# A change to a kernel

A Trainium2 kernel in raw Bass. Each change is traced through the code before it is run; then its result is given, and at the end why.

## The inputs

From the reference program:

~~~python
D_MODEL = 2048
BATCH = 1
SEQ = 512
DEPTH = 1
DEC_BATCH = 8
DEC_SEQ = 8
PAST_LEN = 2048
PAGE_SIZE = 128
D_MIX = D_MODEL
W_A = D_MIX // 2
W_B = D_MIX - W_A
HD_A = 128
H_A = W_A // HD_A
CHUNK = 128
H_B = 8
DV_B = W_B // H_B
DH_B = DV_B // 2
D_IN = 2 * W_A + 3 * W_B
D_FF = (11 * D_MODEL) // 4
CONV_W = 3
Q_BLOCK = 128
EPS = 1e-6
SPARE_NUM = 5
SPARE_DEN = 4
kernel_name = 'hymba_gmlp_diffattn_convffn_step'
_drawn_inputs = setup_inputs
def setup_inputs(seed: int = 0) -> dict:
    key = jax.random.key(seed)
    ks = jax.random.split(key, 26)
    n_pages = PAST_LEN // PAGE_SIZE
    n_phys = (DEC_BATCH * n_pages * SPARE_NUM) // SPARE_DEN
    f32 = jnp.float32
    nrm = lambda k, shape, s: jax.random.normal(k, shape, f32) * s
    gain = lambda k, n: 1.0 + 0.05 * jax.random.normal(k, (DEPTH, n), f32)
    perm = jax.random.permutation(ks[5], n_phys)[:DEC_BATCH * n_pages]
    return {
        'x_prompt': nrm(ks[0], (BATCH, SEQ, D_MODEL), 1.0),
        'x_sample': nrm(ks[1], (DEC_BATCH, DEC_SEQ, D_MODEL), 1.0),
        'cache_k': nrm(ks[2], (DEPTH, n_phys, PAGE_SIZE, H_B, DV_B), 1.0),
        'cache_v': nrm(ks[3], (DEPTH, n_phys, PAGE_SIZE, H_B, DV_B), 1.0),
        'state_conv': nrm(ks[4], (DEPTH, DEC_BATCH, CONV_W - 1, 2 * D_FF), 1.0),
        'page_table': perm.reshape(DEC_BATCH, n_pages).astype(jnp.int32),
        'g_pre_mix': gain(ks[6], D_MODEL),
        'w_in': nrm(ks[7], (DEPTH, D_MODEL, D_IN), D_MODEL ** -0.5),
        'g_v_a': 1.0 + 0.05 * jax.random.normal(ks[8], (DEPTH, H_A, HD_A), f32),
        'w_s': nrm(ks[9], (DEPTH, H_A, CHUNK, CHUNK), CHUNK ** -0.5),
        'b_s': 1.0 + 0.1 * jax.random.normal(ks[10], (DEPTH, H_A, CHUNK), f32),
        'lam_q1': nrm(ks[11], (DEPTH, DH_B), 0.1),
        'lam_k1': nrm(ks[12], (DEPTH, DH_B), 0.1),
        'lam_q2': nrm(ks[13], (DEPTH, DH_B), 0.1),
        'lam_k2': nrm(ks[14], (DEPTH, DH_B), 0.1),
        'g_subln': gain(ks[15], DV_B),
        'w_out': nrm(ks[16], (DEPTH, D_MIX, D_MODEL), D_MIX ** -0.5),
        'g_post_mix': gain(ks[17], D_MODEL),
        'g_pre_ffn': gain(ks[18], D_MODEL),
        'w_up': nrm(ks[19], (DEPTH, D_MODEL, 2 * D_FF), D_MODEL ** -0.5),
        'w_conv': nrm(ks[20], (DEPTH, CONV_W, 2 * D_FF), CONV_W ** -0.5),
        'b_conv': nrm(ks[21], (DEPTH, 2 * D_FF), 0.02),
        'w_down': nrm(ks[22], (DEPTH, D_FF, D_MODEL), D_FF ** -0.5),
        'g_post_ffn': gain(ks[23], D_MODEL),
    }
def setup_inputs(seed=0):
    import zlib
    import numpy as np
    out = dict(_drawn_inputs(seed))
    spreads = {}
    factors = {'b_conv': 3.502}
    for name, (base, spread) in spreads.items():
        noise = np.random.default_rng([zlib.crc32(name.encode()), seed]).standard_normal(out[name].shape)
        drawn = base * np.exp(spread * noise) if base else spread * noise
        out[name] = __import__('jax').numpy.asarray(drawn.astype(out[name].dtype))
    for name, factor in factors.items():
        out[name] = (out[name] * factor).astype(out[name].dtype)
    return out
~~~

## The kernel

This version passes the check below. Parts that the changes do not touch are left out, as marked.

~~~python
import numpy as np
import concourse.bass as bass
from concourse import mybir
P = 128
ALU = mybir.AluOpType
ACT = mybir.ActivationFunctionType
AX = mybir.AxisListType
F32 = mybir.dt.float32
F32R = mybir.dt.float32r
I32 = mybir.dt.int32
D = 2048
SEQ = 512
DB, DT = 8, 8
NS = DB * DT
T = SEQ + NS
TH = T // 2
KD = D // P
# ... lines 18 to 23 left out
KF = FF // P
GRP = 4
ROUNDS = KF // GRP
# ... lines 27 to 32 left out
HL = 4
U_QK, U_V, U_HEADS, U_OUT, U_FFN = 0, 8, 12, 44, 76
IN0, IN1 = 2, 11
HK = KD // 2
OPS = 7
SLOTS = 3
A11, A12, A21, A22 = range(4)
O_A11, O_S1, O_S3, O_S2, O_A12, O_A22, O_S4 = range(OPS)
B12 = OPS
OP_ORDER = (O_A11, O_S1, O_S3, O_S2, O_A12, O_A22, O_S4)
EDGE_ORDER = (O_A11, O_S1, O_A12, O_S3, O_S2, O_A22, O_S4)
FORMS = (O_A11, O_A12, B12, O_S4, O_S1, O_S3, O_S2, O_A22)
# ... lines 45 to 51 stand in the diff
IN_OPS = OPS * IN_N
UP0 = 2
UP_RING = 4 + OPS * (KF - UP0)
UP_OPS = IN_OPS + 4 + UP_RING
PLAIN = (A11, A21, A12, A22)
X_ADDS = KD // 2 - 1
T_MADE = (O_S1, O_S3, O_S2, O_A22)
T_FORM = {O_S1: 0, O_S3: 1, O_S2: 2, O_A22: 3}
X_PARTS = ((0, 2), (2, 4), (4, 8), (8, 12), (12, 16))
# ... lines 61 to 72 left out
def row_of(u):
    return u if u < U_V else u + IN_UNITS
def up_unit(p, role):
    if p == 0:
        return U_FFN + (0, 2, 1, 3)[role]
    return U_FFN + 4 + 24 * ((p - 1) // GRP) + 4 * ((p - 1) % GRP) + (0, 1, 2, 3)[role]
def ops_of(n):
    return EDGE_ORDER if n == KF - 1 else OP_ORDER
def seq(n, o):
    return 4 + OPS * (n - UP0) + ops_of(n).index(o)
def at(n, o):
# ... lines 84 to 101 stand in the diff
    def __init__(self, eng, sem, base, per=0, j=0):
        self.eng, self.sem, self.base, self.per, self.j, self.c = eng, sem, base, per, j, 0
# ... lines 104 to 109 left out
def build(nc, xT, wstream, kpages, vpages, state, ptab, consts, lams, wsT, wblk, bs,
          y_out, k_out, v_out, vs_out, va_out, hist_out):
    zq_d = nc.dram_tensor("zq_d", (H, P, T), F32, kind="Internal").ap()
    qs_d = nc.dram_tensor("qs_d", (P, DB, H * 32), F32, kind="Internal").ap()
# ... lines 114 to 119 stand in the diff
        size = int(np.prod(shape[1:])) * 4
        size = (size + 31) // 32 * 32
        if at is None:
            off = top[0]
            top[0] += size
        else:
            off = at[0]
            at[0] += size
            at[1] = max(at[1], at[0])
        return nc.alloc_sbuf_tensor_at(name, shape, dt, offset=off)
    xh_at = top[0]
    xh = sb("xh", [P, KD, T], F32R)
    xl = sb("xl", [P, KD, T], F32R)
# ... lines 133 to 214 left out
        return nc.alloc_sbuf_tensor_at(name, [P, UNIT], dt, offset=w_at + q * UNIT * 4)
    ua = [unit_at(f"ua{q}", (5, 7, 9, 6)[q], F32) for q in range(4)]
    uh = [unit_at(f"uh{q}", (0, 1, 4)[q], F32R) for q in range(SLOTS)]
    ul = [unit_at(f"ul{q}", (2, 3, 8)[q], F32R) for q in range(SLOTS)]
# ... lines 219 to 246 left out
    st = sb("st", [P, 2 * KF, 16], at=f)
    hs = sb("hs", [P, 2 * KF, 18], at=f)
# ... lines 249 to 256 stand in the diff
    accl = sb("accl", [P, T], at=t_)
    for z in (a, b, b2, c, d, f, g, t_):
        assert z[1] <= TOP, z
    pb = nc.alloc_psum_tensor("pb", [P, 8, 512], F32)
# ... lines 261 to 266 left out
    x_landed = [sem(f"rows_landed{i}") for i in range(len(X_PARTS))]
    r_landed = x_landed[:4]
# ... lines 269 to 276 left out
    t_sum, t_hid, t_lod = (sem(x) for x in ("x_form_sum", "x_form_hi", "x_form_lo"))
# ... lines 278 to 294 left out
    u_landed = [sem(f"unit_landed{q}") for q in range(4)]
    u_half = sem("first_half_used")
    u_hi, u_lo, u_sum, u_used = (sem(x) for x in ("unit_hi", "unit_lo", "unit_sum", "unit_used"))
    f_scaled, f_raw, f_hi, f_lo = (sem(x) for x in ("ffn_scaled", "ffn_sums", "ffn_hi", "ffn_lo"))
    st_landed, st_in, hist_cp, ub_zero = (sem(x) for x in ("state_landed", "state_in", "hist_out", "ub_zero"))
    p1_done, u2_done, u3_done, c11_done, c12_done, c21_done, c22_done = (sem(x) for x in (
        "p1_copied", "u2_done", "u3_done", "c11_done", "c12_done", "c21_done", "c22_done"))
    tap2, tap1, cv_done, gelu_done, gv_done = (sem(x) for x in (
        "tap2_done", "tap1_done", "conv_done", "gelu_done", "gv_done"))
    g_stored = [sem(f"g_stored{i}") for i in range(2)]
# ... lines 305 to 310 stand in the diff
    def halves(ap):
        return ap.rearrange("p (c n) -> p c n", c=2)
    def w_load(base, c, per=0, j=0, eng=None):
# ... lines 314 to 316 left out
        off = row_of(u + 5) * P + (per * P * j if per else 0)
        slot = (c + 5) % RAW
        eng.dma_start(wraw[:, slot, :], wstream[bass.ds(off, P), :]).then_inc(w_landed[slot], 16)
    def w_split_hi(base, c, per=0, j=0):
# ... lines 321 to 323 left out
        sc.activation(wh[:, c % HL, :], wraw[:, c % RAW, :], ACT.Copy).then_inc(w_hi, 1)
    def w_split_lo(base, c, per=0, j=0):
        pl.wait_ge(w_hi, base + c + 5 + (per * j if per else 0))
        pl.tensor_tensor(wl[:, c % HL, :], wraw[:, c % RAW, :], wh[:, c % HL, :].bitcast(F32),
                         ALU.subtract).then_inc(w_lo, 1)
    def unit_mm(bank, base, c, hi, lo, k0, nk, first, last, col=0, per=0, j=0, k_sem=None):
        te.wait_ge(w_lo, base + c + 1 + (per * j if per else 0))
        slot = c % HL
        for kt in range(nk):
            if k_sem is not None:
                te.wait_ge(k_sem, k0 + kt + 1)
            whk = wh[:, slot, col + kt * P:col + (kt + 1) * P]
            wlk = wl[:, slot, col + kt * P:col + (kt + 1) * P]
# ... lines 337 to 343 left out
    def tile_mm(bank, base, c, per=0, j=0, k_sem=None):
        unit_mm(bank, base, c, xh, xl, 0, 8, True, False, per=per, j=j, k_sem=k_sem).then_inc(w_used, 1)
# ... lines 346 to 348 left out
    def tile_out(bank):
        return pb[:, bank:bank + 2, 0:TH]
# ... lines 351 to 365 left out
    def wait_past(eng, sem_, n):
        if type(n) is not int or n > 0:
            eng.wait_ge(sem_, n)
    def add2(eng, out, in0, in1, op=ALU.add):
        return eng.tensor_tensor(out, in0, in1, op)
    def bank(n, o):
        return 4 * (n % 2) + (0, 1, 2, 3, 0, 2, 1)[o]
    def prod(n, o):
# ... lines 374 to 379 stand in the diff
        return ap.rearrange("p (b n) -> p b n", b=DB)
# ... lines 381 to 403 left out
    def _(sp):
# ... lines 405 to 409 left out
        for q, (k0, k1) in enumerate(X_PARTS):
# ... lines 411 to 529 left out
        def out_load(u):
            wait_past(sp, w_lo, out_before(u) + 1)
            row = row_of(u if u < U_FFN else u - 2 * KD)
# ... lines 533 to 547 left out
        def up_load(p, role):
            u = row_of(up_unit(p, role))
            raw = ua if p else za
# ... lines 551 to 568 left out
        def g_store(n):
            sp.wait_ge(gv_done, n + 1)
            sp.dma_start(g_d[n:n + 1].rearrange("a p n -> (a p) n"), gv[n % 2][:]).then_inc(g_stored[n % 2], 16)
        for role in PLAIN:
            sp.wait_ge(u_lo, plain_at(role) + 1)
# ... lines 574 to 577 left out
        for n in range(UP0, KF):
            if n + 1 < KF:
                sp.wait_ge(u_lo, at(n, O_S1) + 1)
                up_load(n + 1, A21)
            g_store(n - 1 if n > UP0 else 0)
            if n + 1 < KF:
                sp.wait_ge(u_sum, 4 * IN_N + 4 * (n - UP0 + 1))
                up_load(n + 1, A11)
                sp.wait_ge(u_lo, at(n, O_A22) + 1)
                up_load(n + 1, A22)
                sp.wait_ge(u_lo, at(n, O_S4) + 1)
# ... lines 589 to 649 stand in the diff
    @block.scalar
    def _(act):
        def first_split_hi(u):
            act.wait_ge(w_landed[u % RAW], 16 * (u // RAW + 1))
            sc.activation(wh[:, u, :], wraw[:, u % RAW, :], ACT.Copy).then_inc(w_hi, 1)
# ... lines 655 to 667 left out
        for q, (k0, k1) in enumerate(X_PARTS):
            act.wait_ge(x_landed[q], 16)
# ... lines 670 to 705 left out
        def t_split_hi(o):
            act.wait_ge(t_sum, 4 if o in (O_S1, O_S3) else 8)
            for c_ in range(2):
                k0, k1 = 4 * c_, 4 * c_ + 4
# ... lines 710 to 1005 left out
        o_ = ops_of(UP0)
# ... lines 1007 to 1022 left out
        for n in range(UP0 + 1, KF):
# ... lines 1024 to 1034 left out
                p1_copy(n)
            gelu(n - 1)
# ... lines 1037 to 1090 stand in the diff
                    y_square(half, k)
        root(1, 2, 7)
    @block.gpsimd
    def _(pool):
        pl.memset(ones[:], 1.0).then_inc(ready, 1)
        pl.memset(ident[:], 0.0).then_inc(pool_c, 1)
        pool.wait_ge(pool_c, 1)
        pl.affine_select(out=ident[:], in_=ident[:], compare_op=ALU.not_equal, fill=1.0, base=0,
                         pattern=[[-1, P]], channel_multiplier=1).then_inc(ready, 1)
        pool.wait_ge(w_hi, 1)
        pl.tensor_tensor(wl[:, 0, :], wraw[:, 0, :], wh[:, 0, :].bitcast(F32), ALU.subtract).then_inc(w_lo, 1)
        pool.wait_ge(w_hi, 2)
        pl.tensor_tensor(wl[:, 1, :], wraw[:, 1, :], wh[:, 1, :].bitcast(F32), ALU.subtract).then_inc(w_lo, 1)
        for u in range(2, 4):
            pool.wait_ge(w_hi, u + 1)
            pl.tensor_tensor(wl[:, u, :], wraw[:, u % RAW, :], wh[:, u, :].bitcast(F32),
                             ALU.subtract).then_inc(w_lo, 1)
        pl.memset(qst[0][:], 0.0)
        pl.memset(qst[1][:], 0.0).then_inc(pool_c, 1)
# ... lines 1110 to 1122 left out
        pl.affine_select(out=maskd[:], in_=maskd[:], compare_op=ALU.is_ge, fill=NEG, base=0,
                         pattern=[[-1, P]], channel_multiplier=1).then_inc(ready, 1)
# ... lines 1125 to 1142 left out
        for u in range(U_OUT + 4, U_FFN):
            pool.wait_ge(w_hi, u + 1)
            pl.tensor_tensor(wl[:, u % HL, :], out_raw(u), wh[:, u % HL, :].bitcast(F32),
                             ALU.subtract).then_inc(w_lo, 1)
# ... lines 1147 to 1151 left out
        def hist_new(n, t):
            pool.wait_ge(c22_done, IN_N + n + 1)
            if t:
                pool.wait_ge(c21_done, IN_N + n + 1)
            else:
                pool.wait_ge(c12_done, IN_N + n + 1)
            f_ = n + KF * t
            pl.tensor_copy(hs[:, f_, 0:2], ubs[n % 2][t][:, SEQ:SEQ + 2])
            pl.tensor_copy(hs[:, f_, 2:18].rearrange("p (b n) -> p b n", b=DB),
                           by_seq(ubs[n % 2][t][:, 2 + SEQ:UB])[:, :, DT:DT + 2]).then_inc(hist_cp, 1)
        pool.wait_ge(st_landed, 16)
        for n in range(KF - 1):
            hist(n, 1)
            hist(n, 0)
            hist_new(n, 1)
# ... lines 1167 to 1181 stand in the diff
        ch = Chain(dve, dve_c, 0)
        ch.link(v.tensor_scalar(gsub[:], cs[:, C_SUB:C_SUB + 1], 1.0 - LAM_INIT, None, ALU.mult))
        def add_x_squares(k0, k1):
            for k in range(k0, k1):
                dve.wait_ge(x_sq, 2 * k + 2)
                wait_past(dve, x_acc, k - 1)
                v.tensor_tensor(acc0[:], acc0[:], sq0[:, k % 2, :, :], ALU.add).then_inc(x_acc, 1)
        for q, (k0, k1) in enumerate(X_PARTS):
            dve.wait_ge(x_landed[q], 16)
# ... lines 1191 to 1603 left out
        for c_ in range(2):
            fill_lo(O_A11, c_)
        out_acc(1, 13)
        for c_ in range(2):
# ... lines 1608 to 1619 left out
        for c_ in range(2):
# ... lines 1621 to 1623 left out
        for c_ in range(2):
# ... lines 1625 to 1724 left out
        o_ = ops_of(UP0)
# ... lines 1726 to 1747 left out
        for n in range(UP0 + 1, KF):
# ... lines 1749 to 1767 left out
            unit_lo(n, o_[5])
# ... lines 1769 to 1781 stand in the diff
        conv(KF - 1, 1)
        conv(KF - 1, 0)
        gate(KF - 1)
        def add_squares(half, k):
            cols = slice(TH * half, TH * (half + 1))
            dve.wait_ge(y_sq, KD + KD * half + k + 1)
            if k == 0:
                v.tensor_copy(accl[:, cols], sql[:, 0, cols]).then_inc(y_acc, 1)
# ... lines 1790 to 1809 stand in the diff
            for q in range(k, k + 2):
                v.tensor_tensor(y[:, q, cols], y[:, q, cols], R[:, cols], ALU.mult).then_inc(y_tmp, 1)
            for q in range(k, k + 2):
                dve.wait_ge(y_tmp, KD * half + q + 1)
# ... lines 1814 to 1833 stand in the diff
                    y_two(0, 2 * (m - 3))
# ... lines 1835 to 1838 left out
    def _(pe):
# ... lines 1840 to 1849 left out
        unit_mm(4, U_QK, 4, xh, xl, 0, 8, True, False).then_inc(w_used, 1)
        sum_squares(6, (x_acc, X_ADDS, acc0[:, 0, :]), (x_acc, X_ADDS, acc0[:, 1, :]))
        unit_mm(4, U_QK, 5, xh, xl, 8, 8, False, True).then_inc(w_used, 1)
        pe.wait_ge(sq_root, 1)
        tile_mm(6, U_QK, 6)
        def in_op(n, o):
# ... lines 1856 to 1886 left out
            opens, again = o in (O_A11, O_S1, O_S3, O_S2), o in (O_A12, O_A22, O_S4)
            for k in range(HK):
                whk, wlk = h_[:, k * P:(k + 1) * P], l_[:, k * P:(k + 1) * P]
                if o in T_FORM:
# ... lines 1891 to 1893 left out
                    xhk, xlk = t_hi[:, f_, k, :], t_lo[:, f_, k, :]
                else:
                    kk, half = {O_A11: (k, 0), O_A12: (HK + k, 0), O_S4: (HK + k, 1)}[o]
# ... lines 1897 to 2144 left out
        for role in (A11, A21, A12, A22):
            first_op(role, 1)
        pe.wait_ge(sq_root, 5)
        def up_op(n, o):
# ... lines 2149 to 2169 left out
            opens, again = o in (O_A11, O_S1, O_S3, O_S2), o in (O_A12, O_A22, O_S4)
            for k in range(HK):
                if n == UP0 and k % 4 == 0:
                    pe.wait_ge(f_lo, 2 * FORMS.index(o) + k // 4 + 1)
                whk, wlk = h_[:, k * P:(k + 1) * P], l_[:, k * P:(k + 1) * P]
                xhk, xlk = reg[o][:, 0, k, :], reg[o][:, 1, k, :]
# ... lines 2176 to 2178 left out
            m.then_inc(u_used, 1)
        def plain_op(role):
            q = PLAIN.index(role)
            pe.wait_ge(u_lo, plain_at(role) + 1)
            first = role in (A11, A21)
            for half in range(2):
                form = ((O_A11, B12) if first else (O_A12, O_S4))[half]
                out = prod(1, ((O_A12, O_S4) if role in (A11, A12) else (O_A22, O_S2))[half])
                for k in range(HK):
                    whk, wlk = uh[q % SLOTS][:, k * P:(k + 1) * P], ul[q % SLOTS][:, k * P:(k + 1) * P]
                    xhk, xlk = reg[form][:, 0, k, :], reg[form][:, 1, k, :]
                    te.matmul(out, whk, xhk, start=first and k == 0, stop=False)
                    te.matmul(out, whk, xlk, start=False, stop=False)
                    m = te.matmul(out, wlk, xhk, start=False, stop=not first and k == HK - 1)
            m.then_inc(u_used, 1)
        for role in PLAIN:
            plain_op(role)
# ... lines 2196 to 2233 stand in the diff
_OUTS = [((P, KD, T), "y"), ((H, P, T), "k"), ((H, 4, P, P), "v"), ((NS, H, P), "vs"), ((NS, H, P), "va"),
         ((P, 2 * KF, 18), "hist")]
def _tiles(w):
    return w.reshape(w.shape[0] // P, P, w.shape[1] // P, P).transpose(2, 0, 1, 3)
def _units(tiles):
    n = tiles.shape[0]
# ... lines 2240 to 2256 left out
def kernel(**inputs):
# ... lines 2258 to 2265 left out
    row = np.arange(P)
# ... lines 2267 to 2289 left out
    for shape, name in _OUTS:
# ... lines 2291 to 2303 left out
~~~

## The check

Each version is built for the chip and then run in the instruction-level simulator with its race detector on. The run must end, and the outputs must be finite and agree with the reference within bounds. A version can fail by a data race, a semaphore race, a deadlock, NaN or inf, wrong values, a read of memory that it has not written, or a refusal by the build. The simulator fills memory that was never written with NaN and refuses most reads of bytes that still belong to an earlier tile.

## Change 1, to the kernel above

~~~diff
--- before.py
+++ after.py
@@ -45,7 +45,13 @@
 FIRST_USE = ((0, A11), (0, A12), (0, A21), (0, A22), (1, A11), (1, A21), (1, A12), (1, A22))
 U_END = U_FFN + 2 * KD
 U_WIDE = U_OUT + 6
-DN_GROUPS = ((0, 4, None), (4, 7, None), (7, 11, 0), (7, 11, 1))
+HM = KD // 2
+MID0, LAST0 = 4, 7
+MP = GRP // 2 * (LAST0 - MID0)
+MW = MP * P
+N_FIRST = HM * MID0
+N_MID = OPS * HM
+LAST_PARTS = ((0, 7), (7, 10), (10, 13), (13, 16))
 IN_UNITS = 4 * (IN1 - IN0)
 UNITS = U_FFN + 2 * 2 * KF + KF * KD // 8 + IN_UNITS
 IN_N = IN1 - IN0
@@ -84,18 +90,29 @@
     return IN_OPS + 4 + seq(n, o)
 def plain_at(role):
     return IN_OPS + 4 + PLAIN.index(role)
-DN_ORDER = [(g, mm, r) for g, (r0, r1, _) in enumerate(DN_GROUPS) for mm in range(KD // 2) for r in range(r0, r1)]
+FIRST_ORDER = [(mm, r) for mm in range(HM) for r in range(MID0)]
+LAST_ORDER = ([(0, mm, r) for r in range(LAST0, ROUNDS) for mm in range(2)]
+              + [(0, mm, r) for mm in range(2, HM) for r in range(LAST0, ROUNDS)]
+              + [(1, mm, r) for mm in range(HM) for r in range(LAST0, ROUNDS)])
 DN_RAW = (A21, A11, A22, A12)
+MID_AT = UP_OPS + N_FIRST
+LAST_AT = MID_AT + N_MID
+def mid_order(m):
+    return EDGE_ORDER if m == HM - 1 else OP_ORDER
+def mid_at(m, o):
+    return MID_AT + OPS * m + mid_order(m).index(o)
+def last_slot(k):
+    return (k + KD - 7) % KD
 def in_order(n):
     return EDGE_ORDER if n == IN0 else OP_ORDER
 def in_seq(n, o):
     return OPS * (n - IN0) + in_order(n).index(o)
-def dn_slot(q):
-    return (UP_RING + q) % SLOTS
-def dn_last(g, mm):
-    return max(q for q, (a, b, _) in enumerate(DN_ORDER) if (a, b) == (g, mm))
-def g_place(r):
-    return next((g, r - r0) for g, (r0, r1, _) in enumerate(DN_GROUPS) if r0 <= r < r1)
+def ring(at_):
+    return (at_ - IN_OPS - 4) % SLOTS
+def first_last(mm):
+    return UP_OPS + GRP * mm + GRP - 1
+def last_last(half, mm):
+    return LAST_AT + max(p for p, (a, b, _) in enumerate(LAST_ORDER) if (a, b) == (half, mm))
 def down_unit(r, mm):
     return U_FFN + 4 + 24 * r + 16 + mm - (4 if r == ROUNDS - 1 else 0)
 class Chain:
@@ -114,6 +131,7 @@
     ks_d = nc.dram_tensor("ks_d", (P, DB, H * DT), F32, kind="Internal").ap()
     mix_d = nc.dram_tensor("mix_d", (P, KD, T), F32, kind="Internal").ap()
     h_d = nc.dram_tensor("h_d", (P, KD, T), F32, kind="Internal").ap()
+    form_d = nc.dram_tensor("form_d", (3, 2, P, MP * TH), F32, kind="Internal").ap()
     g_d = nc.dram_tensor("g_d", (KF, P, T), F32, kind="Internal").ap()
     top = [16512]
     def sb(name, shape, dt=F32, at=None):
@@ -249,8 +267,8 @@
     ubs.append([sb(f"ub{2 + i}", [P, UB], at=f) for i in range(2)])
     y = nc.alloc_sbuf_tensor_at("y", [P, KD, T], F32, offset=free0)
     g = [free0 + KD * T * 4, 0]
-    gbh = sb("gbh", [P, 12, T], F32R, at=g)
-    gbl = sb("gbl", [P, 12, T], F32R, at=g)
+    gq = nc.alloc_sbuf_tensor_at("gq", [P, 8, MP, TH], F32R, offset=g[0])
+    gq_raw = sb("gq_raw", [P, 8, MP, TH], at=g)
     t_ = [free0 + KD * T * 4, 0]
     hres = sb("hres", [P, KD, T], at=t_)
     sql = sb("sql", [P, 2, T], at=t_)
@@ -305,6 +323,7 @@
     hist_stored = sem("hist_stored")
     gd_landed = m_landed
     g_hi, g_lo = sem("g_hi"), sem("g_lo")
+    form_landed, quarter_landed, form_stored, g_sum = x_landed[0:3], x_landed[3], x_landed[4], t_sum
     dn_ready, dn_done = sem("down_ready"), sem("down_added")
     y_tmp, y_done, y_stored, ssq_mm = (sem(x) for x in ("y_scaled", "y_done", "y_stored", "ssq_mm"))
     v, sc, pl, te, sy = nc.vector, nc.scalar, nc.gpsimd, nc.tensor, nc.sync
@@ -374,6 +393,21 @@
         return pb[:, bank(n, o), 0:TH]
     def view(half_k, half_t, k0, k1):
         return mix[:, HK * half_k + k0:HK * half_k + k1, TH * half_t:TH * (half_t + 1)]
+    MID_SRC = {O_A11: A11, O_S1: A21, O_S3: A11, O_S2: A11, O_A12: A12, O_A22: A22, O_S4: A12}
+    Q_HI = {O_A11: 6, O_S1: 7, O_S3: 5, O_S2: 2}
+    Q_LO = {O_A11: 0, O_S1: 4, O_S3: 1, O_S2: 3}
+    STAGED = (O_A12, O_A22, O_S4)
+    def staged_at(o):
+        j = 3 * STAGED.index(o)
+        return [t[:, j:j + 3, :].rearrange("p k n -> p (k n)") for t in (xl, xh)]
+    def mid_form(o, i):
+        if o in Q_HI:
+            return gq[:, Q_HI[o], i, :], gq[:, Q_LO[o], i, :]
+        k = 3 * STAGED.index(o) + i // 2
+        cols = slice(TH * (i % 2), TH * (i % 2 + 1))
+        return xl[:, k, cols], xh[:, k, cols]
+    def flat(ap):
+        return ap.rearrange("p i n -> p (i n)")
     def smp_new(ap):
         return ap[:, 2 + SEQ:UB].rearrange("p (b n) -> p b n", b=DB)[:, :, 2:2 + DT]
     def by_seq(ap):
@@ -589,61 +623,120 @@
                 up_load(n + 1, A12)
             if n == UP0:
                 g_store(1)
-        def g_load(r, ap):
-            sp.dma_start(ap, g_d[GRP * r:GRP * r + GRP].rearrange("k p n -> p k n")).then_inc(gd_landed[g_place(r)[1]], 16)
-        def down_load(q):
+        def g_load(r):
+            sp.dma_start(xh[:, GRP * r:GRP * r + GRP, :].bitcast(F32), g_d[GRP * r:GRP * r + GRP].rearrange("k p n -> p k n")
+                         ).then_inc(gd_landed[r], 16)
+        def last_g_load(i):
+            k0, k1 = LAST_PARTS[i]
+            sp.dma_start(xh[:, last_slot(k0):last_slot(k0) + k1 - k0, :].bitcast(F32),
+                         g_d[GRP * LAST0 + k0:GRP * LAST0 + k1].rearrange("k p n -> p k n")).then_inc(gd_landed[i], 16)
+        def unit_load(q, r, mm):
+            u = row_of(down_unit(r, mm))
+            sp.dma_start(ua[DN_RAW[q % 4]][:], wstream[u * P:(u + 1) * P, :]).then_inc(u_landed[DN_RAW[q % 4]], 16)
+        def first_unit_load(q):
             if q >= 4:
                 sp.wait_ge(u_lo, UP_OPS + q - 3)
             elif DN_RAW[q] == A11:
                 sp.wait_ge(u_sum, 4 * IN_N + 4 * (KF - UP0))
             else:
                 sp.wait_ge(u_lo, at(KF - 1, {A21: O_S1, A22: O_A22, A12: O_S4}[DN_RAW[q]]) + 1)
-            _, mm, r = DN_ORDER[q]
-            u = row_of(down_unit(r, mm))
-            sp.dma_start(ua[DN_RAW[q % 4]][:], wstream[u * P:(u + 1) * P, :]).then_inc(u_landed[DN_RAW[q % 4]], 16)
+            mm, r = FIRST_ORDER[q]
+            unit_load(q, r, mm)
+        def mid_load(m, role):
+            u = row_of(down_unit(MID0, m))
+            rows = wstream[u * P:(u + 24 * (LAST0 - MID0)) * P, 2 * P * role:2 * P * (role + 1)]
+            sp.dma_start(ua[role][:, 0:MW].rearrange("p (a n) -> p a n", n=2 * P),
+                         rows.rearrange("(a b p) n -> b p a n", b=24, p=P)[0]).then_inc(u_landed[role], 16)
+        def last_unit_load(p_):
+            if p_ >= 4:
+                sp.wait_ge(u_lo, LAST_AT + p_ - 3)
+            elif DN_RAW[p_] == A11:
+                sp.wait_ge(u_sum, 4 * IN_N + 4 * (KF - UP0) + 4 * HM)
+            else:
+                sp.wait_ge(u_lo, mid_at(HM - 1, {A21: O_S1, A22: O_A22, A12: O_S4}[DN_RAW[p_]]) + 1)
+            _, mm, r = LAST_ORDER[p_]
+            unit_load(p_, r, mm)
+        def quarter_load(s_, c_, half):
+            rows = g_d[GRP * MID0:GRP * LAST0, :, TH * half:TH * (half + 1)].rearrange("(r c j) p n -> c j p r n", c=2, j=2)
+            for j in range(2):
+                sp.dma_start(gq_raw[:, s_].rearrange("p (r j) n -> p j r n", j=2)[:, j], rows[c_, j]
+                             ).then_inc(quarter_landed, 16)
+        def form_store(o, hi_, lo_):
+            for i, s_ in enumerate((hi_, lo_)):
+                sp.dma_start(form_d[STAGED.index(o), i], flat(gq[:, s_]).bitcast(F32)).then_inc(form_stored, 16)
+        def form_load(o):
+            for i, ap in enumerate(staged_at(o)):
+                sp.dma_start(ap.bitcast(F32), form_d[STAGED.index(o), i]).then_inc(form_landed[STAGED.index(o)], 16)
         sp.wait_ge(g_stored[1], 16 * 8)
         sp.wait_ge(g_stored[0], 16 * 8)
-        down_load(0)
+        first_unit_load(0)
         sp.wait_ge(u_used, at(KF - 1, O_A11) + 1)
         for r in range(2):
-            g_load(r, xh[:, GRP * r:GRP * r + GRP, :].bitcast(F32))
+            g_load(r)
         sp.wait_ge(u_used, at(KF - 1, O_A12) + 1)
         for r in range(2, 4):
-            g_load(r, xh[:, GRP * r:GRP * r + GRP, :].bitcast(F32))
-        down_load(1)
-        down_load(2)
-        down_load(3)
+            g_load(r)
+        for q in range(1, 4):
+            first_unit_load(q)
         g_store(KF - 1)
         sp.wait_ge(hist_cp, 2 * KF)
         sp.dma_start(hist_out, hs[:]).then_inc(hist_stored, 16)
-        for q in range(4, 16):
-            down_load(q)
+        for q in range(4, 7):
+            first_unit_load(q)
         sp.wait_ge(g_stored[0], 16 * KF // 2)
         sp.wait_ge(g_stored[1], 16 * KF // 2)
         sp.wait_ge(hist_stored, 16)
-        for r in range(4, 7):
-            g_load(r, gbl[:, GRP * (r - 4):GRP * (r - 3), :].bitcast(F32))
-        for q in range(16, 36):
-            down_load(q)
-        sp.wait_ge(u_used, UP_OPS + 32)
-        for r in range(7, 11):
-            g_load(r, xh[:, GRP * (r - 7):GRP * (r - 6), :].bitcast(F32))
-        for q in range(36, 60):
-            down_load(q)
+        for c_ in range(2):
+            for half in range(2):
+                quarter_load(2 * c_ + half, c_, half)
+        for q in range(7, N_FIRST):
+            first_unit_load(q)
+            if q == 14:
+                sp.wait_ge(g_lo, KD + 2)
+                form_store(O_A12, 4, 6)
+                form_store(O_S4, 5, 7)
+            if q == 20:
+                sp.wait_ge(g_lo, KD + 3)
+                form_store(O_A22, 5, 2)
+        for q, role in enumerate(DN_RAW):
+            sp.wait_ge(u_lo, MID_AT - 3 + q)
+            mid_load(0, role)
+        sp.wait_ge(form_stored, 16 + 96)
+        for q, o in enumerate(STAGED):
+            sp.wait_ge(u_used, MID_AT - 3 + q)
+            form_load(o)
+        sp.wait_ge(u_used, MID_AT)
+        last_g_load(0)
+        for m in range(HM - 1):
+            sp.wait_ge(u_lo, mid_at(m, O_S1) + 1)
+            mid_load(m + 1, A21)
+            sp.wait_ge(u_sum, 4 * IN_N + 4 * (KF - UP0) + 4 * m + 4)
+            mid_load(m + 1, A11)
+            sp.wait_ge(u_lo, mid_at(m, O_A22) + 1)
+            mid_load(m + 1, A22)
+            sp.wait_ge(u_lo, mid_at(m, O_S4) + 1)
+            mid_load(m + 1, A12)
+        last_unit_load(0)
+        sp.wait_ge(u_used, mid_at(HM - 1, O_A12) + 1)
+        last_g_load(1)
+        for p_ in range(1, 4):
+            last_unit_load(p_)
+        sp.wait_ge(u_used, mid_at(HM - 1, O_A22) + 1)
+        last_g_load(2)
+        sp.wait_ge(u_used, LAST_AT)
+        last_g_load(3)
         def y_store(half, k):
             sp.wait_ge(y_done, KD * half + k + 2)
             sp.dma_start(y_out[:, k:k + 2, TH * half:TH * (half + 1)], y[:, k:k + 2, TH * half:TH * (half + 1)]
                          ).then_inc(y_stored, 16)
-        for q in range(60, len(DN_ORDER)):
-            down_load(q)
-            if q == 63:
-                sp.wait_ge(u_used, UP_OPS + 56)
-            if q in (64, 70, 76, 82):
-                i = (q - 64) // 6
+        for p_ in range(4, len(LAST_ORDER)):
+            last_unit_load(p_)
+            if p_ in (8, 14, 20, 26):
+                i = (p_ - 8) // 6
                 sp.wait_ge(h_stored[i], 32)
                 sp.dma_start(hres[:, 4 * i:4 * i + 4, :], h_d[:, 4 * i:4 * i + 4, :]).then_inc(r_landed[i], 16)
-            if q >= 112:
-                y_store(0, 2 * (q - 112))
+            if p_ >= 56:
+                y_store(0, 2 * (p_ - 56))
         for k in range(0, KD, 2):
             y_store(1, k)
         sp.wait_ge(y_stored, 16 * KD)
@@ -1037,54 +1130,89 @@
             unit_hi(n, o_[4])
             unit_hi(n, o_[5])
             unit_hi(n, o_[6])
-        def down_hi(q):
-            act.wait_ge(u_landed[DN_RAW[q % 4]], 16 * IN_N + 16 * (KF + q // 4 + 1))
-            if q >= SLOTS:
-                act.wait_ge(u_used, UP_OPS + q - SLOTS + 1)
+        def ring_hi(at_, raw):
+            act.wait_ge(u_used, at_ - SLOTS + 1)
+            n_ = raw.shape[-1]
+            sc.activation(uh[ring(at_)][:, 0:n_], raw, ACT.Copy).then_inc(u_hi, 1)
+        def first_hi_(q):
+            role = DN_RAW[q % 4]
+            act.wait_ge(u_landed[role], 16 * (IN_N + KF + q // 4 + 1))
+            ring_hi(UP_OPS + q, ua[role][:])
+        def mid_hi(m, o):
+            if o in (O_A11, O_A12, O_A22):
+                act.wait_ge(u_landed[{O_A11: A11, O_A12: A12, O_A22: A22}[o]], 16 * (IN_N + KF + HM + m + 1))
             else:
-                act.wait_ge(u_used, UP_OPS - SLOTS + q + 1)
-            sc.activation(uh[dn_slot(q)][:], ua[DN_RAW[q % 4]][:], ACT.Copy).then_inc(u_hi, 1)
-        def g_split_hi(grp, k):
-            past = (16, 48, 0, 0)[k // GRP]
-            act.wait_ge(gd_landed[k // GRP], past + 16 * (grp + 1 if k // GRP < 3 else 1 + grp // 2))
-            gh_, gl_ = (gbh, gbl) if grp == 1 else (xl, xh)
-            sc.activation(gh_[:, k, :], gl_[:, k, :].bitcast(F32), ACT.Copy).then_inc(g_hi, 1)
+                act.wait_ge(u_sum, 4 * IN_N + 4 * (KF - UP0) + 4 * m + {O_S3: 1, O_S1: 2, O_S2: 3, O_S4: 4}[o])
+            ring_hi(mid_at(m, o), ua[MID_SRC[o]][:, 0:MW])
+        def last_hi(p_):
+            role = DN_RAW[p_ % 4]
+            act.wait_ge(u_landed[role], 16 * (IN_N + KF + 2 * HM + p_ // 4 + 1))
+            ring_hi(LAST_AT + p_, ua[role][:])
+        def g_split_hi(k):
+            act.wait_ge(gd_landed[k // GRP], (16, 48, 0, 0)[k // GRP] + 16)
+            sc.activation(xl[:, k, :], xh[:, k, :].bitcast(F32), ACT.Copy).then_inc(g_hi, 1)
+        def last_g_hi(i):
+            k0, k1 = LAST_PARTS[i]
+            act.wait_ge(gd_landed[i], (16, 48, 0, 0)[i] + 32)
+            for k in range(k0, k1):
+                sc.activation(xl[:, last_slot(k), :], xh[:, last_slot(k), :].bitcast(F32), ACT.Copy).then_inc(g_hi, 1)
+        def quarter_hi(raw, to):
+            sc.activation(flat(gq[:, to]), flat(gq_raw[:, raw]), ACT.Copy).then_inc(g_hi, 1)
         act.wait_ge(u_used, at(KF - 1, O_S1) + 1)
         for k in range(KD):
             if k == HK:
                 act.wait_ge(u_used, at(KF - 1, O_S3) + 1)
-            g_split_hi(0, k)
+            g_split_hi(k)
             if k in (5, 7):
-                down_hi((k - 5) // 2)
+                first_hi_((k - 5) // 2)
             if k == 5:
                 c11(KF - 1)
         conv_tap2(KF - 1, 1)
         conv_tap2(KF - 1, 0)
-        down_hi(2)
+        first_hi_(2)
         gelu(KF - 1)
-        for q in range(3, 18):
-            down_hi(q)
-        for k in range(12):
-            g_split_hi(1, k)
-            down_hi(18 + k)
-        for q in range(30, 36):
-            down_hi(q)
-        for k in range(KD):
-            g_split_hi(2, k)
-            down_hi(36 + k)
-        for q in range(52, 60):
-            down_hi(q)
+        for q in range(3, N_FIRST):
+            first_hi_(q)
+            if q == 8:
+                act.wait_ge(quarter_landed, 16 + 128)
+                quarter_hi(2, 4)
+                quarter_hi(3, 5)
+            if q == 16:
+                act.wait_ge(g_sum, 8 + 4)
+                quarter_hi(2, 5)
+            if q == 18:
+                quarter_hi(0, 6)
+                quarter_hi(4, 7)
+            if q == 25:
+                act.wait_ge(form_stored, 16 + 96)
+                quarter_hi(1, 5)
+                quarter_hi(3, 2)
+        for m in range(HM):
+            for i, o in enumerate(mid_order(m)):
+                mid_hi(m, o)
+                if m == 2 and i == 3:
+                    last_g_hi(0)
+        last_hi(0)
+        last_g_hi(1)
+        last_hi(1)
+        last_hi(2)
+        last_g_hi(2)
+        last_g_hi(3)
+        last_hi(3)
         def y_square(half, k):
-            act.wait_ge(dn_done, 2 * KD + KD * half + k + 1)
+            act.wait_ge(dn_done, KD + KD * half + k + 1)
             wait_past(act, y_acc, X_ADDS + (KD - 1) * half + k - 1)
             if k < 2:
-                act.wait_ge(u_used, UP_OPS + 56)
+                act.wait_ge(u_used, LAST_AT)
             cols = slice(TH * half, TH * (half + 1))
             sc.activation(sql[:, k % 2, cols], y[:, k, cols], ACT.Square).then_inc(y_sq, 1)
+        done = 4
         for half in range(2):
-            for mm in range(KD // 2):
-                for q in range(60 + 32 * half + 4 * mm, min(64 + 32 * half + 4 * mm, len(DN_ORDER))):
-                    down_hi(q)
+            for mm in range(HM):
+                upto = min(last_last(half, mm) - LAST_AT + 5, len(LAST_ORDER))
+                for p_ in range(done, upto):
+                    last_hi(p_)
+                done = upto
                 if half and mm == 0:
                     root(0, 0, 6)
                 for k in range(2 * mm, 2 * mm + 2):
@@ -1167,15 +1295,19 @@
             hist_new(n, 0)
         hist(KF - 1, 1)
         hist(KF - 1, 0)
-        for q in range(len(DN_ORDER)):
+        def ring_lo(at_, q):
+            pool.wait_ge(u_hi, at_ + 1)
+            pl.tensor_tensor(ul[ring(at_)][:], ua[DN_RAW[q % 4]][:], uh[ring(at_)][:].bitcast(F32),
+                             ALU.subtract).then_inc(u_lo, 1)
+        pool.wait_ge(u_lo, UP_OPS)
+        for q in range(N_FIRST):
             if q == 2:
                 hist_new(KF - 1, 1)
                 hist_new(KF - 1, 0)
-            if q == 0:
-                pool.wait_ge(u_lo, UP_OPS)
-            pool.wait_ge(u_hi, UP_OPS + q + 1)
-            pl.tensor_tensor(ul[dn_slot(q)][:], ua[DN_RAW[q % 4]][:], uh[dn_slot(q)][:].bitcast(F32),
-                             ALU.subtract).then_inc(u_lo, 1)
+            ring_lo(UP_OPS + q, q)
+        pool.wait_ge(u_lo, LAST_AT)
+        for p_ in range(len(LAST_ORDER)):
+            ring_lo(LAST_AT + p_, p_)
     @block.vector
     def _(dve):
         dve.wait_ge(c_landed, 16)
@@ -1769,13 +1901,23 @@
             sums_u(n)
             sum_c22(n)
             unit_lo(n, o_[6])
-        def g_split_lo(grp, k):
-            dve.wait_ge(g_hi, (0, 16, 28)[grp] + k + 1)
-            gh_, gl_ = (gbh, gbl) if grp == 1 else (xl, xh)
-            v.tensor_tensor(gl_[:, k, :], gl_[:, k, :].bitcast(F32), gh_[:, k, :].bitcast(F32),
-                            ALU.subtract).then_inc(g_lo, 1)
+        def g_split_lo(k):
+            dve.wait_ge(g_hi, k + 1)
+            v.tensor_tensor(xh[:, k, :], xh[:, k, :].bitcast(F32), xl[:, k, :].bitcast(F32), ALU.subtract).then_inc(g_lo, 1)
+        def last_g_lo(i):
+            for k in range(*LAST_PARTS[i]):
+                z = last_slot(k)
+                dve.wait_ge(g_hi, KD + OPS + k + 1)
+                v.tensor_tensor(xh[:, z, :], xh[:, z, :].bitcast(F32), xl[:, z, :].bitcast(F32), ALU.subtract
+                                ).then_inc(g_lo, 1)
+        def quarter_lo(n_, raw, hi_, to):
+            dve.wait_ge(g_hi, KD + n_ + 1)
+            v.tensor_tensor(flat(gq[:, to]), flat(gq_raw[:, raw]), flat(gq[:, hi_]).bitcast(F32), ALU.subtract
+                            ).then_inc(g_lo, 1)
+        def quarter_sum(to, a_, b_, op):
+            v.tensor_tensor(flat(gq_raw[:, to]), flat(gq_raw[:, a_]), flat(gq_raw[:, b_]), op).then_inc(g_sum, 1)
         for k in range(KD):
-            g_split_lo(0, k)
+            g_split_lo(k)
             if k == 7:
                 sum_c21(KF - 1)
                 sum_c12(KF - 1)
@@ -1790,20 +1932,78 @@
             else:
                 dve.wait_ge(y_acc, X_ADDS + (KD - 1) * half + k)
                 v.tensor_tensor(accl[:, cols], accl[:, cols], sql[:, k % 2, cols], ALU.add).then_inc(y_acc, 1)
-        def down_sum(grp, m):
+        def first_sum(m):
             if m % 2:
-                dve.wait_ge(u_used, UP_OPS + dn_last(grp, m // 2) + 1)
+                dve.wait_ge(u_used, first_last(m // 2) + 1)
             else:
-                dve.wait_ge(dn_ready, KD // 2 * grp + m // 2 + 1)
-            half = DN_GROUPS[grp][2]
-            if half is None:
-                ym, out = halves(y[:, m, :]), tile_out(2 * (m % 4))
+                dve.wait_ge(dn_ready, m // 2 + 1)
+            v.tensor_copy(halves(y[:, m, :]), tile_out(2 * (m % 4))).then_inc(dn_done, 1)
+        def mid_lo(m, o):
+            z = ring(mid_at(m, o))
+            dve.wait_ge(u_hi, mid_at(m, o) + 1)
+            v.tensor_tensor(ul[z][:, 0:MW], ua[MID_SRC[o]][:, 0:MW], uh[z][:, 0:MW].bitcast(F32), ALU.subtract
+                            ).then_inc(u_lo, 1)
+        def raw_sum(to, a_, b_, op):
+            v.tensor_tensor(ua[to][:, 0:MW], ua[a_][:, 0:MW], ua[b_][:, 0:MW], op).then_inc(u_sum, 1)
+        def sums_of(m):
+            return 4 * IN_N + 4 * (KF - UP0) + 4 * m
+        def mid_s3(m):
+            dve.wait_ge(u_landed[A21], 16 * (IN_N + KF + HM + m + 1))
+            dve.wait_ge(u_lo, mid_at(m, O_A11) + 1)
+            raw_sum(A11, A11, A21, ALU.subtract)
+        def mid_s1(m):
+            dve.wait_ge(u_landed[A22], 16 * (IN_N + KF + HM + m + 1))
+            dve.wait_ge(u_sum, sums_of(m) + 1)
+            raw_sum(A21, A21, A22, ALU.add)
+        def mid_s2(m):
+            dve.wait_ge(u_lo, mid_at(m, O_S3) + 1)
+            raw_sum(A11, A22, A11, ALU.subtract)
+        def mid_s4(m):
+            dve.wait_ge(u_sum, sums_of(m) + 3)
+            dve.wait_ge(u_lo, mid_at(m, O_A12) + 1)
+            raw_sum(A12, A12, A11, ALU.subtract)
+        def y_at(m, row, half):
+            return y[:, 2 * m + row, TH * half:TH * (half + 1)]
+        def y_p1(m):
+            dve.wait_ge(u_used, mid_at(m, O_A11) + 1)
+            if m == 0:
+                dve.wait_ge(dn_done, KD)
+            v.tensor_tensor(y_at(m, 0, 0), y_at(m, 0, 0), prod(m, O_A11), ALU.add).then_inc(p1_done, 1)
+        def y_p5(m):
+            dve.wait_ge(u_used, mid_at(m, O_S1) + 1)
+            v.tensor_tensor(y_at(m, 1, 1), y_at(m, 1, 1), prod(m, O_S1), ALU.add).then_inc(c22_done, 1)
+        def y_p7(m):
+            dve.wait_ge(u_used, mid_at(m, O_S3) + 1)
+            dve.wait_ge(c22_done, IN_N + KF + m + 1)
+            v.tensor_tensor(y_at(m, 1, 1), y_at(m, 1, 1), prod(m, O_S3), ALU.add).then_inc(u3_done, 1)
+        def y_u(m):
+            dve.wait_ge(u_used, mid_at(m, O_S2) + 1)
+            dve.wait_ge(u3_done, IN_N + KF - UP0 + m + 1)
+            three = y[:, 2 * m:2 * m + 2, :].rearrange("p m n -> p (m n)")[:, TH:4 * TH].rearrange("p (c n) -> p c n", n=TH)
+            v.tensor_tensor(three, three, pb[:, bank(m, O_A11):bank(m, O_A11) + 1, 0:TH].to_broadcast([P, 3, TH]), ALU.add
+                            ).then_inc(u2_done, 1)
+        def y_p2(m):
+            dve.wait_ge(u_used, mid_at(m, O_A12) + 1)
+            dve.wait_ge(p1_done, IN_N + KF - UP0 + m + 1)
+            v.tensor_tensor(y_at(m, 0, 0), y_at(m, 0, 0), prod(m, O_S2), ALU.add).then_inc(c11_done, 1)
+        def y_p4(m):
+            dve.wait_ge(u_used, mid_at(m, O_A22) + 1)
+            dve.wait_ge(u2_done, IN_N + KF - UP0 + m + 1)
+            v.tensor_tensor(y_at(m, 1, 0), y_at(m, 1, 0), prod(m, O_A22), ALU.add).then_inc(c21_done, 1)
+        def y_p3(m):
+            dve.wait_ge(u_used, mid_at(m, O_S4) + 1)
+            dve.wait_ge(u2_done, IN_N + KF - UP0 + m + 1)
+            v.tensor_tensor(y_at(m, 0, 1), y_at(m, 0, 1), prod(m, O_S4), ALU.add).then_inc(c12_done, 1)
+        def last_sum(half, m):
+            if m % 2:
+                dve.wait_ge(u_used, last_last(half, m // 2) + 1)
             else:
-                ym, out = y[:, m, TH * half:TH * (half + 1)], pb[:, 2 * (m % 4) + half, 0:TH]
-            if grp == 0:
-                v.tensor_copy(ym, out).then_inc(dn_done, 1)
-            else:
-                v.tensor_tensor(ym, ym, out, ALU.add).then_inc(dn_done, 1)
+                dve.wait_ge(dn_ready, HM * (half + 1) + m // 2 + 1)
+            if m == 0:
+                for done in (c11_done, c12_done, c21_done, c22_done):
+                    dve.wait_ge(done, IN_N + KF + HM)
+            ym = y[:, m, TH * half:TH * (half + 1)]
+            v.tensor_tensor(ym, ym, pb[:, 2 * (m % 4) + half, 0:TH], ALU.add).then_inc(dn_done, 1)
         def y_two(half, k):
             cols = slice(TH * half, TH * (half + 1))
             dve.wait_ge(r_landed[k // 4], 48)
@@ -1814,20 +2014,65 @@
                 v.scalar_tensor_tensor(out=y[:, q, cols], in0=y[:, q, cols], scalar=cs[:, C_LAST + q:C_LAST + q + 1],
                                        in1=hres[:, q, cols], op0=ALU.mult, op1=ALU.add).then_inc(y_done, 1)
         for m in range(KD):
-            down_sum(0, m)
-            if m in (9, 11, 13):
-                for k in range(2 * (m - 9), 2 * (m - 7)):
-                    g_split_lo(1, k)
-        for m in range(KD):
-            down_sum(1, m)
-            if 3 <= m < 11:
-                g_split_lo(2, 2 * m - 6)
-                g_split_lo(2, 2 * m - 5)
+            first_sum(m)
+            if m == 3:
+                quarter_lo(0, 2, 4, 6)
+                quarter_lo(1, 3, 5, 7)
+            if m == 6:
+                dve.wait_ge(form_stored, 16 + 64)
+                quarter_sum(4, 1, 0, ALU.subtract)
+                quarter_sum(1, 3, 1, ALU.subtract)
+                dve.wait_ge(g_sum, 8 + 2)
+                quarter_sum(3, 1, 0, ALU.add)
+                dve.wait_ge(g_sum, 8 + 3)
+                quarter_sum(2, 2, 3, ALU.subtract)
+            if m == 8:
+                quarter_lo(2, 2, 5, 2)
+            if m == 10:
+                quarter_lo(3, 0, 6, 0)
+                quarter_lo(4, 4, 7, 4)
+            if m == 13:
+                quarter_lo(5, 1, 5, 1)
+                quarter_lo(6, 3, 2, 3)
+        dve.wait_ge(u_lo, MID_AT)
+        for m in range(HM):
+            o_ = mid_order(m)
+            mid_lo(m, o_[0])
+            mid_s3(m)
+            mid_s1(m)
+            if m:
+                y_p2(m - 1)
+                y_p4(m - 1)
+            mid_lo(m, o_[1])
+            if m:
+                y_p3(m - 1)
+            mid_lo(m, o_[2])
+            if m < HM - 1:
+                mid_s2(m)
+            y_p1(m)
+            mid_lo(m, o_[3])
+            if m == HM - 1:
+                mid_s2(m)
+            y_p5(m)
+            mid_lo(m, o_[4])
+            mid_s4(m)
+            y_p7(m)
+            mid_lo(m, o_[5])
+            y_u(m)
+            mid_lo(m, o_[6])
+            if m == 3:
+                last_g_lo(0)
+        y_p2(HM - 1)
+        last_g_lo(1)
+        y_p4(HM - 1)
+        y_p3(HM - 1)
+        last_g_lo(2)
+        last_g_lo(3)
         for half in range(2):
             for m in range(KD):
                 if m:
                     add_squares(half, m - 1)
-                down_sum(2 + half, m)
+                last_sum(half, m)
                 if half and m == 2:
                     recip(0, 6)
                 if half and 3 <= m < 11:
@@ -2196,38 +2441,104 @@
         for n in range(UP0, KF):
             for o in ops_of(n):
                 up_op(n, o)
-        def down_op(q, grp, mm, r):
-            r0, r1, half = DN_GROUPS[grp]
-            gh_, gl_ = (gbh, gbl) if grp == 1 else (xl, xh)
-            pe.wait_ge(u_lo, UP_OPS + q + 1)
+        def first_unit(q, mm, r):
+            at_ = UP_OPS + q
+            pe.wait_ge(u_lo, at_ + 1)
             for a in range(2):
                 m_ = 2 * mm + a
-                b_ = 2 * (m_ % 4)
-                if r == r0:
-                    wait_past(pe, dn_done, KD * grp + m_ - 3)
+                if r == 0:
+                    wait_past(pe, dn_done, m_ - 3)
                 for kk in range(GRP):
-                    k = GRP * (r - r0) + kk
+                    k = GRP * r + kk
                     if mm == 0 and a == 0:
-                        pe.wait_ge(g_lo, (0, 16, 28, 28)[grp] + k + 1)
+                        pe.wait_ge(g_lo, k + 1)
                     o = (a * GRP + kk) * P
-                    whk, wlk = uh[dn_slot(q)][:, o:o + P], ul[dn_slot(q)][:, o:o + P]
-                    for n in range(2) if half is None else (half,):
-                        te.matmul(pb[:, b_ + n, 0:TH], whk, gh_[:, k, n * TH:(n + 1) * TH],
-                                  start=r == r0 and kk == 0, stop=False)
-                        te.matmul(pb[:, b_ + n, 0:TH], whk, gl_[:, k, n * TH:(n + 1) * TH], start=False, stop=False)
-                        m = te.matmul(pb[:, b_ + n, 0:TH], wlk, gh_[:, k, n * TH:(n + 1) * TH],
-                                      start=False, stop=r == r1 - 1 and kk == GRP - 1)
-                if r == r1 - 1 and a == 0:
+                    whk, wlk = uh[ring(at_)][:, o:o + P], ul[ring(at_)][:, o:o + P]
+                    for n in range(2):
+                        out, cols = pb[:, 2 * (m_ % 4) + n, 0:TH], slice(n * TH, (n + 1) * TH)
+                        te.matmul(out, whk, xl[:, k, cols], start=k == 0, stop=False)
+                        te.matmul(out, whk, xh[:, k, cols], start=False, stop=False)
+                        m = te.matmul(out, wlk, xl[:, k, cols], start=False, stop=k == KD - 1)
+                if r == MID0 - 1 and a == 0:
                     m.then_inc(dn_ready, 1)
             m.then_inc(u_used, 1)
-            return m
-        for q, (grp, mm, r) in enumerate(DN_ORDER):
+        def mid_op(m_, o):
+            at_ = mid_at(m_, o)
+            pe.wait_ge(u_lo, at_ + 1)
+            two_back = IN_N + KF + m_ - 1
+            if o == O_A11:
+                if m_ < 2:
+                    pe.wait_ge(dn_done, KD - 2 + 2 * m_)
+                else:
+                    pe.wait_ge(u2_done, two_back - UP0)
+                if m_ == 0:
+                    pe.wait_ge(g_lo, KD + OPS)
+            elif o == O_S1:
+                if m_ >= 2:
+                    pe.wait_ge(c12_done, two_back)
+            elif o == O_S3:
+                if m_ >= 2:
+                    pe.wait_ge(c21_done, two_back)
+            elif o == O_A12:
+                if m_ >= 2:
+                    pe.wait_ge(c11_done, two_back)
+            elif o == O_S2:
+                pe.wait_ge(p1_done, two_back - UP0 + 2)
+            elif o == O_A22:
+                pe.wait_ge(u3_done, two_back - UP0 + 2)
+            else:
+                pe.wait_ge(c22_done, two_back + 2)
+            if m_ == 0 and o in STAGED:
+                pe.wait_ge(form_landed[STAGED.index(o)], 16 + 32)
+            b_ = bank(m_, {O_S2: O_A11, O_A12: O_S2}.get(o, o))
+            opens, again = o in (O_A11, O_S1, O_S3, O_A12), o in (O_S2, O_A22, O_S4)
+            out = pb[:, b_, 0:TH]
+            for i in range(MP):
+                whk, wlk = uh[ring(at_)][:, i * P:(i + 1) * P], ul[ring(at_)][:, i * P:(i + 1) * P]
+                xhk, xlk = mid_form(o, i)
+                te.matmul(out, whk, xhk, start=opens and i == 0, stop=False, skip_group_check=again)
+                te.matmul(out, whk, xlk, start=False, stop=False, skip_group_check=again)
+                m = te.matmul(out, wlk, xhk, start=False, stop=i == MP - 1, skip_group_check=again)
+            m.then_inc(u_used, 1)
+        def last_unit(p_, half, mm, r):
+            at_ = LAST_AT + p_
+            pe.wait_ge(u_lo, at_ + 1)
+            for a in range(2):
+                m_ = 2 * mm + a
+                if r == LAST0:
+                    pe.wait_ge(dn_done, KD + max(KD * half + m_ - 3, 0))
+                    if half == 0 and m_ < 4:
+                        pe.wait_ge(c21_done if m_ % 2 else u2_done,
+                                   IN_N + KF + (0 if m_ % 2 else -UP0) + HM - 1 + m_ // 2)
+                    if half and m_ == 0:
+                        pe.wait_ge(c12_done, IN_N + KF + HM)
+                        pe.wait_ge(c11_done, IN_N + KF + HM)
+                for kk in range(GRP):
+                    k = GRP * (r - LAST0) + kk
+                    if half == 0 and mm == 0 and a == 0:
+                        pe.wait_ge(g_lo, KD + OPS + k + 1)
+                    o = (a * GRP + kk) * P
+                    z, cols = last_slot(k), slice(half * TH, (half + 1) * TH)
+                    whk, wlk = uh[ring(at_)][:, o:o + P], ul[ring(at_)][:, o:o + P]
+                    out = pb[:, 2 * (m_ % 4) + half, 0:TH]
+                    te.matmul(out, whk, xl[:, z, cols], start=k == 0, stop=False)
+                    te.matmul(out, whk, xh[:, z, cols], start=False, stop=False)
+                    m = te.matmul(out, wlk, xl[:, z, cols], start=False, stop=k == KD - 1)
+                if r == ROUNDS - 1 and a == 0:
+                    m.then_inc(dn_ready, 1)
+            m.then_inc(u_used, 1)
+        for q, (mm, r) in enumerate(FIRST_ORDER):
             if q in (0, 4):
                 for done in (c11_done, c12_done, c21_done):
                     pe.wait_ge(done, IN_N + KF - 1 + q // 4)
                 pe.wait_ge(u2_done, IN_N + KF - 3 + q // 4)
-            down_op(q, grp, mm, r)
-            if q == 89:
+            first_unit(q, mm, r)
+        for m_ in range(HM):
+            for o in mid_order(m_):
+                mid_op(m_, o)
+        for p_, (half, mm, r) in enumerate(LAST_ORDER):
+            last_unit(p_, half, mm, r)
+            if p_ == 33:
                 half_sums(0, (y_acc, X_ADDS + KD - 1, accl[:, 0:TH]), (y_sq, 2 * KD, sql[:, 1, 0:TH]))
         half_sums(2, (y_acc, X_ADDS + 2 * KD - 2, accl[:, TH:T]), (y_sq, 3 * KD, sql[:, 1, TH:T]))
     block.__exit__(None, None, None)
~~~

### Trace

1. Hunks in order.
 - Constants: the middle rounds 4 to 6 become a seven-product scheme. `HM`=8, `MP`=6, `MW`=768, `N_FIRST`=32, `N_MID`=56. `MID_AT`, `LAST_AT`, `mid_at`, `ring` and `last_slot` are new.
 - DRAM: `form_d` is added.
 - SBUF: `gbh`/`gbl` become `gq` and `gq_raw` at one address.
 - Semaphores: `form_landed`, `quarter_landed` and `form_stored` name `x_landed[0:3]`, `[3]` and `[4]`; `g_sum` names `t_sum`.
 - Helpers: `MID_SRC`, `Q_HI`, `Q_LO`, `staged_at`, `mid_form`.
 - SP queue: unit loads, quarter loads, form stores and loads, and last g loads.
 - ACT: `ring_hi`, `mid_hi`, `last_g_hi`, `quarter_hi`.
 - Pool: `ring_lo` for the first and last units only.
 - DVE: raw sums, `mid_lo`, quarter sums, adds into `y`.
 - PE: `first_unit`, `mid_op`, `last_unit`.

2. Counts. KF=44, IN_N=9, IN_OPS=63, UP_RING=4+7*42=298, UP_OPS=365, so MID_AT=397 and LAST_AT=453. `ring(365)`=298%3, the old `dn_slot(0)`. Each raw role is loaded 8 times in the first part (32/4), so `IN_N + KF + HM + m + 1` in `mid_hi` and `+ 2 * HM` in `last_hi` follow on exactly.

3. Space. `gq` takes 8*6*288*4 = 55296 bytes. The two old buffers took 2*12*576*4 = 55296. There is no growth.

4. Does `mid_load` pick the right tiles? A unit has eight 128-column tiles, indexed a*4+kk. Role r takes columns 256r to 256r+255: role 0 is a=0, kk=0,1 and role 3 is a=1, kk=2,3. Rounds are 24 units apart, and `b=24` with `[0]` gives three blocks. `quarter_load` maps (r, c, j) to tile i=2r+j of K half c, which agrees with `mid_form`. Slots 0 to 3 hold B11, B12, B21, B22.

5. Is the algebra right? `mid_s3` leaves A11-A21, `mid_s1` A21+A22, `mid_s2` A22-S3 = S2, and `mid_s4` A12-S2. For the forms, slot 4 takes B12-B11, slot 1 B22-B12, slot 3 slot1+B11 = B22-B12+B11, and slot 2 B21 minus that, the negated T4. In PSUM, S2 adds onto the A11 bank, A22 onto the S3 bank (P7 minus P4), S4 onto the S1 bank (P5+P3), and A12 opens bank 3. `y_u` adds P1+P6 to three quadrants; `y_p5` and `y_p7` finish (1,1), `y_p4` (1,0), `y_p3` (0,1), and `y_p1`, `y_p2` (0,0). This is the Winograd form.

6. Raw buffer reuse. `mid_load(m + 1, A21)` waits for the low part of S1; A11 waits for four sums, the last of which read S2; A22 and A12 wait for the low parts of A22 and S4. First trip: `mid_load(0, A21)` waits `u_lo` 394 = 365+29, the release of unit 28, whose role is A21. Each closes on its own wait.

7. Does the reuse of the `x_landed` semaphores count correctly? `r_landed = x_landed[:4]`. The residual loads still do `.then_inc(r_landed[i], 16)`, once per i, at p_ = 8, 14, 20, 26. The unchanged consumer in `y_two` is `dve.wait_ge(r_landed[k // 4], 48)`.

8. What do these semaphores hold before the down phase? In the passing kernel the `hres` load adds 16 to `r_landed[i]` once, and the wait for 48 must be reachable. So the value before that load is at least 32; with 16 it would end at 32 and the kernel would hang. For the wait to protect `hres`, it is exactly 32. The first 16 is the x load (`act.wait_ge(x_landed[q], 16)`); the other 16 comes in left-out lines. It precedes the down phase, because every SP line from there on is printed and has no such increment before the `hres` load.

9. Test `quarter_landed = x_landed[3]` with base 32. `quarter_load` runs four times with two DMAs each, so eight DMAs add 128 and the full value is 160. ACT waits `act.wait_ge(quarter_landed, 16 + 128)`, that is 144 = 32 + 112. Seven DMAs' worth of increments meet it. `quarter_hi(2, 4)` and then `quarter_hi(3, 5)` read raw slots 2 and 3, which are the last four DMAs. The last one, slot 3 with j=1, need not have landed. The DMA page of the Trainium skill states that only the full increment says that all data has landed, and that two DMAs in flight on one semaphore can fill each other's counts.

10. Could another wait cover that eighth DMA? Before q == 8 ACT waits on `u_landed`, `u_used` and the gelu inputs. The unit loads at q = 4 to 6 were issued before the quarter loads, and q = 7 and 8 were issued after them, on other semaphores. `first_hi_(8)` waits for the landing of unit load 8, which SP issued later. DVE's `quarter_lo(1, 3, 5, 7)` waits only `g_hi`, so it rests on the same waits of ACT. The count of 144 on `quarter_landed` does not by itself order that write before these reads.

11. `form_landed` has the same fault. Base 32 plus two DMAs gives 64, but PE waits `16 + 32` = 48. One DMA's worth of increments passes it while the `xh` or `xl` part is in flight.

12. `y_two` is short too. After the form loads `r_landed[0:3]` stand at 64 and `r_landed[3]` at 160, so the wait for 48 takes in no `hres` load. The wait itself does not order DVE's reads of `hres` after the load.

13. Is `form_stored` short as well? `x_landed[4]` lies outside `r_landed`. It holds 16 from x; three forms of two stores add 96, so 112 is the full count, and `16 + 64` covers the first two forms. On the printed lines this closes.

14. Could the short wait be reported as a semaphore race? The passing code already waits for part of a stream: `sp.wait_ge(g_stored[1], 16 * 8)` with many later stores issued on that queue. So a partial count alone is evidently accepted. What fails is the memory access that the count does not cover.

15. Remaining places. `hres` overlays `gq`, but its loads follow `sp.wait_ge(u_used, LAST_AT)`. For the last g loads, parts 0 to 2 of `last_slot` give slots 9 to 15, 0 to 2 and 3 to 5. These match the release of forms S4, A12 and A22 in `staged_at`, and part 0 (slots 9 to 15) lies outside the staged columns 0 to 8. Those close on `u_used`.

16. Weighing. Algebra, ring slots and raw buffers hold. Three waits on the reused `x_landed` semaphores are 16 or more too low. The earliest is the quarter wait on ACT, then the form wait on PE, then the residual wait on DVE. Each leaves at least one DMA out of its count, and no wait becomes unreachable, so a hang is not expected. The forecast is a data race on `gq_raw` between the last quarter load and its split.

Verdict before the run: it fails with a data race (chance of passing: 7 in 100).

### Result

The version failed with a semaphore race.

~~~text
SemaphoreRace: PE (I-27158) waits for semaphore $111 rows_landed0 >= 48, which can be met by SP (I-2744) (incremented it to 48) and also by SP (I-2745) (incremented it to 64): on hardware the wait may pass after either.
~~~

## Trying a fix

Step 11 found it: `form_landed[0]` is `rows_landed0`, semaphore $111, and PE's `16 + 32` is the 48 that SP's I-2744 reaches before I-2745 makes it 64. Steps 9 and 12 name the same stale base in the `quarter_landed` and `r_landed` waits; those are mended too.

~~~diff
--- before.py
+++ after.py
@@ -1175,5 +1175,5 @@
             first_hi_(q)
             if q == 8:
-                act.wait_ge(quarter_landed, 16 + 128)
+                act.wait_ge(quarter_landed, 32 + 128)
                 quarter_hi(2, 4)
                 quarter_hi(3, 5)
@@ -2007,5 +2007,5 @@
         def y_two(half, k):
             cols = slice(TH * half, TH * (half + 1))
-            dve.wait_ge(r_landed[k // 4], 48)
+            dve.wait_ge(r_landed[k // 4], 48 + (128 if k // 4 == 3 else 32))
             for q in range(k, k + 2):
                 v.tensor_tensor(y[:, q, cols], y[:, q, cols], R[:, cols], ALU.mult).then_inc(y_tmp, 1)
@@ -2490,5 +2490,5 @@
                 pe.wait_ge(c22_done, two_back + 2)
             if m_ == 0 and o in STAGED:
-                pe.wait_ge(form_landed[STAGED.index(o)], 16 + 32)
+                pe.wait_ge(form_landed[STAGED.index(o)], 32 + 32)
             b_ = bank(m_, {O_S2: O_A11, O_A12: O_S2}.get(o, o))
             opens, again = o in (O_A11, O_S1, O_S3, O_A12), o in (O_S2, O_A22, O_S4)
~~~

The waits become 64 for a form, 160 for the quarters, and 80 or 176 for the residual rows. Each equals the full count at its point, and the `hres` increments follow the earlier waits through `u_used` and `u_lo`, so all stay reachable without ambiguity. The base of 32 is confirmed by the message for index 0 only; indices 1 to 3 and the 16 under `form_stored` rest on inference. A fault hidden behind the first remains the main risk. Chance of passing: 80 in 100.

The patched version passed the check.

The pass confirms that the three waits together clear the check; no hunk ran alone, and the patched version was not run on a chip. The patch cures the fault and gives up only overlap that was unsafe. One phrase of the cause is false, "the same stale base": in `y_two` the 48 had the right base of 32 and left out the new increments. The bases of indices 1 to 3 were inferred across left-out lines.

## Why change 1 failed

For a wait for at least a count, an increment that it does not count is safe when ordered after the wait, or after the increments that the wait counted. The second DMA of `form_load` was ordered after neither. Before the change, the one residual load was the last increment on each of these semaphores, and the wait took in all of them.

A chip could be harmed too. The DMA page of the Trainium skill says that completion is not FIFO per issuing engine and that two DMAs in flight on one semaphore can fill each other's count, so PE could read stale `xl` or `xh`. That harm was not run on a chip.

The trace in hindsight. Steps 8, 9, 11 and 12 have the right base and the right three shortfalls; the patched version corrects all three. Step 14 went wrong: it asked whether the short wait is a semaphore race and dismissed it because `sp.wait_ge(g_stored[1], 16 * 8)` also waits for part of a stream. It never checked whether those increments can be in flight together. Stores of one parity reuse `gv[n % 2]`, so they are likely serialised by a wait before each refill. The printed `for i, ap in enumerate(staged_at(o))` starts both form loads with no wait between them. Step 11's own phrase, one DMA's worth of increments passing the wait, already described a wait that different increments can meet.

Step 16 therefore named a data race on `gq_raw`. The message reports the case of step 11; why the quarter wait was not reported is not shown.

Step 13 left the order out: `16 + 64` is safe because SP's third form, the `form_store` at `q == 20`, waits `g_lo` `KD + 3`, which DVE reaches after that wait. Step 15 pairs the parts wrongly: `staged_at(O_S4)` holds columns 6 to 8, which part 3 refills after `sp.wait_ge(u_used, LAST_AT)`, while part 0 (slots 9 to 15) matches no staged form; its conclusion still holds.

To carry over. When a change reuses a DMA semaphore under a new name, recompute its starting count and every later wait on it. If a DMA's increment that a wait does not count is ordered neither after that wait nor after the increments that it counted, and no earlier wait already shows the count reached, expect a semaphore race, and stale data where a read relies on the wait.
